# A change to a kernel

A Trainium2 kernel in Tile. Each change is traced through the code before it is run; then its result is given, and at the end why.

## The inputs

From the reference program:

~~~python
D_MODEL = 1024
BATCH = 1
SEQ = 512
DEPTH = 1
DEC_BATCH = 8
DEC_SEQ = 16
PAST_LEN = 128
CHUNK = 64
Q_BLOCK = 2 * CHUNK
H_A = 16
D_HEAD_A = 64
D_A = H_A * D_HEAD_A
H_B = 16
D_HEAD_B = 64
D_B = H_B * D_HEAD_B
W_LORA = 64
A_LORA = 64
C_A = 4 * D_A
C_GATE = 2 * D_MODEL
C_SHIFT = 3 * D_B + W_LORA + A_LORA + D_B
N_IN = C_A + C_GATE + C_SHIFT
B_SPLITS = (D_B, 2 * D_B, 3 * D_B, 3 * D_B + W_LORA, 3 * D_B + W_LORA + A_LORA)
EPS = 1e-6
LNX_EPS = 64e-5
kernel_name = "hybrid_stickbreak_rwkv7_stream_step"
_first_inputs = setup_inputs
_narrow_inputs = setup_inputs
~~~

The reference program's inputs, by name, type and shape:

~~~text
x_prompt: float32 [1, 512, 1024]
x_sample: float32 [8, 16, 1024]
cache_sb_k: float32 [1, 8, 16, 128, 64]
cache_sb_v: float32 [1, 8, 16, 128, 64]
state_shift: float32 [1, 8, 1, 4224]
state_wkv: float32 [1, 8, 16, 64, 64]
norm_g: float32 [1, 1024]
w_in: float32 [1, 1024, 10368]
mu_shift: float32 [1, 4224]
w0: float32 [1, 1024]
w2: float32 [1, 64, 1024]
a0: float32 [1, 1024]
a2: float32 [1, 64, 1024]
k_k: float32 [1, 1024]
k_a: float32 [1, 1024]
r_k: float32 [1, 16, 64]
lnx_g: float32 [1, 1024]
lnx_b: float32 [1, 1024]
w_o_a: float32 [1, 1024, 1024]
w_o_b: float32 [1, 1024, 1024]
w_out: float32 [1, 1024, 1024]
final_norm_g: float32 [1024]
~~~

## The kernel

This version passes the check below. Parts that the changes do not touch are left out, as marked.

~~~python
from contextlib import ExitStack
import numpy as np
import concourse.bass as bass
import concourse.tile as tile
from concourse import mybir
F32 = mybir.dt.float32
F32R = mybir.dt.float32r
BF16 = mybir.dt.bfloat16
AF = mybir.ActivationFunctionType
ALU = mybir.AluOpType
PSUM = bass.MemoryType.PSUM
T = 640
TP = 512
D = 1024
NB = 8
# ... lines 16 to 21 stand in the diff
NSH = 33
CSH = 4224
CONST_COLS = dict(ident=128, maskp=128, masks=128, bones=128, rmask=640, msk4=4)
BF_COLS = ("ident", "mneg", "mnew0", "mnew1")
def make_consts():
# ... lines 27 to 43 left out
    first = np.where(tok < 512, tok % 64 == 0, tok % 16 == 0)
    out["rmask"] = np.broadcast_to(np.where(first, 0.0, 1.0), (128, 640))
    out["msk4"] = ((r[:, None] % 64) // 16 == np.arange(4)[None, :]).astype(float)
    return np.ascontiguousarray(np.concatenate(
        [out[n] for n in CONST_COLS] + [out[n] for n in BF_COLS], axis=1).astype(np.float32))
class Clock:
    LAT = 0.25
    def __init__(self):
        self.free = dict(pe=0.0, act=0.0, dve=0.0, pool=0.0, dma=0.0)
        self.ready = {}
        self.by = {}
        self.used = {}
# ... lines 56 to 61 stand in the diff
            self.used[name] = self.used.get(ring[-bufs], 0.0)
        ring.append(name)
    def replaced(self, tag):
        ring = self.rings.get(tag, [9])
        return ring[-ring[0]] if len(ring) > ring[0] else None
    def bank_at(self, tag):
        return self.used.get(self.replaced(tag), 0.0)
    def wrap(self, eng, obj):
        return _Eng(self, eng, obj)
# ... lines 71 to 90 stand in the diff
    n = 1
    for d in ap.shape[1:]:
        n *= d
    return n
class _Pool:
    def __init__(self, clk, cm, name, bufs):
        self.clk, self.cm, self.name, self.bufs = clk, cm, name, bufs
    def __enter__(self):
        self.p = self.cm.__enter__()
        self.names, self.since = [], self.clk.closed
# ... lines 101 to 110 stand in the diff
        self.clk.bank((self.name, tag or name), bufs or self.bufs, _name(t))
        return t
class _Eng:
    def __init__(self, clk, eng, obj):
        self.clk, self.eng, self.obj = clk, eng, obj
    def __getattr__(self, op):
        f = getattr(self.obj, op)
        def call(*a, **k):
# ... lines 119 to 151 left out
            elif e == "pool":
                d = 0.12 + n * (0.00205 if op == "tensor_tensor" else 0.001)
# ... lines 154 to 160 stand in the diff
class Driver:
    def __init__(self, clk):
        self.clk = clk
        self.streams = []
        self.n = 0
    def spawn(self, gen, prio):
        self.n += 1
        self.streams.append([prio, self.n, [], None, gen])
    def _step(self, s):
# ... lines 170 to 176 left out
        else:
            s[2] = list(y)
    def run(self, main):
# ... lines 180 to 185 stand in the diff
                    if not s[3]():
# ... lines 187 to 191 left out
                if soon is None or at < soon[0]:
                    soon = (at, s)
# ... lines 194 to 211 left out
            assert soon is not None, "streams wait on each other"
            self._step(soon[1])
def body(tc, ins, outs, dbg=None):
    nc = tc.nc
    dbg = dbg or {}
    clk = Clock()
    drv = Driver(clk)
    es = ExitStack()
    def pool(name, bufs=1, side="left", **kw):
        return _Pool(clk, tc.tile_pool(name=name, bufs=bufs, side=side, reuse_waits="tile", **kw),
                     name, bufs)
# ... lines 223 to 226 left out
    def bank(which):
        p, tag = {"g": (psG, "g"), "a": (psA, "a"), "b": (psB, "b"), "c": (psC, "c")}[which]
        t = p.tile([128, 512], F32, tag=tag, name="ps_" + tag)
        clk.bank(tag, {"g": 3, "a": 2, "b": 2, "c": 1}[tag], _name(t))
        return t
    held = set()
    def take(which, *need, hold=False):
        while True:
            yield [which, *need]
            old = clk.replaced(which)
            if old not in held:
                break
            yield lambda: old not in held
        t = bank(which)
        if hold:
            held.add(_name(t))
        return t
    def give(t):
        held.discard(_name(t))
    PE = clk.wrap("pe", nc.tensor)
    mm, tp = PE.matmul, PE.transpose
    act = clk.wrap("act", nc.scalar).activation
# ... lines 249 to 254 stand in the diff
        V.scalar_tensor_tensor(out=out, in0=in0, scalar=scalar, in1=in1, op0=op0, op1=op1)
    def vtt(out, in0, in1, op):
        V.tensor_tensor(out=out, in0=in0, in1=in1, op=op)
    def gtt(out, in0, in1, op):
        G.tensor_tensor(out=out, in0=in0, in1=in1, op=op)
    cpool = es.enter_context(pool("const"))
    wpool = es.enter_context(pool("w", bufs=2))
    xpool_cm = pool("xT", side="right")
    xpool = xpool_cm.__enter__()
    cst = cpool.tile([128, sum(CONST_COLS.values())], F32, name="cst")
    cview, off = {}, 0
    for n, w in CONST_COLS.items():
        cview[n] = cst[:, off:off + w]
        off += w
    ident = cview["ident"]
# ... lines 270 to 273 left out
    shf = cpool.tile([128, 9, NSH], F32, name="shf")
    zero1 = cpool.tile([128, 1], F32, name="zero1")
    MU, W0, A0, KK, KA, RK, LG, LB, NG = 0, 33, 41, 49, 57, 65, 73, 81, 89
    def pcol(base, j, rows=slice(0, 128)):
# ... lines 278 to 292 stand in the diff
        jobs[i].raw = raw
    def wsplit(i):
        if i >= len(jobs):
            return
        j = jobs[i]
        j.hi = wpool.tile([128, 8, 128], F32R, tag="whi", name="whi")
        j.lo = wpool.tile([128, 8, 128], F32R, tag="wlo", name="wlo")
        act(out=j.hi, in_=j.raw, func=AF.Copy)
    def wlow(i):
        if i < len(jobs):
            j = jobs[i]
# ... lines 304 to 311 stand in the diff
            j = jobs[i]
            pre(i + 2)
            if j.gate is not None:
# ... lines 315 to 317 left out
            rl = j.rl() if callable(j.rl) else j.rl
# ... lines 319 to 343 left out
        V.tensor_scalar(out=t, in0=t, scalar1=-0.5, scalar2=1.5, op0=ALU.mult, op1=ALU.add)
# ... lines 345 to 375 left out
            st = sp.tile([128, 5], F32, name="st")
# ... lines 377 to 422 left out
    def mixer(j, get_dst, post=None):
        def cons(half, ps):
            dst = get_dst(half)
            mu, om = pcol(MU, j), omu[:, j:j + 1]
            if half == 0:
                act(out=dst[:, 0:320], in_=ps[:, 0:320], func=AF.Copy, scale=om)
                stt(dst[:, 1:320], ps[:, 0:319], mu, dst[:, 1:320], ALU.mult, ALU.add)
            else:
                act(out=dst[:, 320:640], in_=ps[:, 2:322], func=AF.Copy, scale=om)
                stt(dst[:, 320:512], ps[:, 1:193], mu, dst[:, 320:512], ALU.mult, ALU.add)
                ds = dst[:, 512:640].rearrange("p (b t) -> p b t", b=NB)
                pv = ps[:, 194:322].rearrange("p (b t) -> p b t", b=NB)
                stt(ds[:, :, 1:16], pv[:, :, 0:15], mu, ds[:, :, 1:16], ALU.mult, ALU.add)
                stt(ds[:, :, 0], ssft[:, :, j], mu, ds[:, :, 0], ALU.mult, ALU.add)
                V.tensor_copy(shf[:, :, j], ps[:, 193:322:16])
                if post is not None:
                    post()
        return cons
    rw = {}
    flags = {}
    dr = {}
    drp = es.enter_context(tc.tile_pool(name="dr", bufs=1, space=bass.MemoryType.DRAM))
    def flag(*k):
        return lambda: flags.get(k, False)
    def setf(*k):
        flags[k] = True
    def allf(*ks):
        return lambda: all(flags.get(k, False) for k in ks)
# ... lines 451 to 462 stand in the diff
                dma(out=s0[e * 64:(e + 1) * 64, :, h, :],
# ... lines 464 to 487 stand in the diff
            ps = yield from take("a")
            mm(ps[:, :320], lhsT=cview["bones"], rhs=nrm[:, c], start=True, stop=True)
# ... lines 490 to 506 left out
        G.tensor_copy(wc[:, 8:16], e1s[:, :, 16])
        for q in range(4):
# ... lines 509 to 514 stand in the diff
        G.tensor_scalar(out=nrm, in0=av, scalar1=pcol(KA, p), scalar2=omka[:, p:p + 1],
                        op0=ALU.mult, op1=ALU.add)
# ... lines 517 to 526 left out
        for h in range(2):
# ... lines 528 to 537 left out
                e1s[rs, :, 1:17].rearrange("p (g b) t -> p g b t", g=2), ALU.mult)
            vtt(BK[rs, :, h, :], av[rs].rearrange("p (c t) -> p c t", c=10),
# ... lines 540 to 546 stand in the diff
            n = c1 - c0
            msk = cview["maskp"] if c0 < 8 else cview["masks"]
# ... lines 549 to 559 left out
                yield [H]
        setf("amat", p)
# ... lines 562 to 567 stand in the diff
            ps = yield from take("a")
            pv = ps.rearrange("p (i x) -> p i x", i=4)
# ... lines 570 to 579 left out
        for c0, c1 in ((0, 4), (4, 8), (8, 10)):
            ps = yield from take("a")
            pv = ps.rearrange("p (c x) -> p c x", c=4)
# ... lines 583 to 598 stand in the diff
        for q in range(4):
            rq = slice(32 * q, 32 * q + 32)
# ... lines 601 to 604 left out
        V.transpose(out=INV.rearrange("p t s -> p (t s)"), in_=STG.rearrange("p t u -> p (t u)"))
        yield [INV]
        tmp = inv.tile([128, 256], F32, tag="itmp", name="itmp")
        eng = G
# ... lines 609 to 618 left out
        V.transpose(out=STG.rearrange("p t u -> p (t u)"), in_=INV.rearrange("p t s -> p (t s)"))
        yield [STG]
        for q in range(4):
            rq = slice(32 * q, 32 * q + 32)
            i = q % 2
            src = STG[rq, :, 0:10].rearrange("p t u -> p u t")
            act(out=AB[rq, :, 32 * i:32 * i + 32], in_=src, func=AF.Copy)
        yield [AB]
        V.transpose(out=STG, in_=INV.rearrange("p t s -> p s t"))
# ... lines 628 to 633 stand in the diff
                a = slice(64 * h, 64 * h + 32)
# ... lines 635 to 640 stand in the diff
        yield [Y]
        pst = yield from take("a")
# ... lines 643 to 652 left out
    def samp(p):
        yield flag("prep1", p)
        o = rw[p]
# ... lines 656 to 664 stand in the diff
        for q in range(4):
            tp(ps[:, q * 128:(q + 1) * 128], o["s0r"][:, q].rearrange("p h k -> p (h k)"), ident)
        act(out=S0T.rearrange("p b v -> p (b v)"), in_=ps, func=AF.Copy)
        yield [S0T]
        ps = yield from take("a")
# ... lines 670 to 749 left out
    def sstate(p):
# ... lines 751 to 761 left out
        sn = ch.tile([128, 8, 64], F32, tag="sn", name="sn")
        vtt(sn, psn.rearrange("p (b v) -> p b v", b=8), S0T, ALU.add)
# ... lines 764 to 787 stand in the diff
        rst = ch.tile([128, 10], F32, tag="rst", name="rst")
        rv = ch.tile([128, 10], F32, tag="rv", name="rv")
        rt = ch.tile([128, 10], F32, tag="rt", name="rt")
        V.tensor_scalar_add(out=rv, in0=mv[:, :, 1], scalar1=LNX_EPS)
# ... lines 792 to 794 left out
        V.reciprocal(out=rst, in_=rst)
# ... lines 796 to 799 left out
        yield [S8]
        ps = yield from take("b")
# ... lines 802 to 809 stand in the diff
            ps = yield from take("b")
            pv = ps.rearrange("p (i x) -> p i x", i=4)
# ... lines 812 to 820 left out
        onf, sz = on.rearrange("p i c t -> p (i c t)"), Oa.rearrange("p c v -> p (c v)")
# ... lines 822 to 828 left out
        to_dram(("oB", p), zb)
        setf("post", p)
# ... lines 831 to 837 stand in the diff
                h["sp"] = wpool.tile([128, T], F32, tag="zm", name="sp", bufs=2)
            c = slice(half * 320, half * 320 + 320)
            act(out=h["sp"][:, c], in_=ps[:, :320], func=AF.Copy)
            if half == 1:
                to_dram(key, h["sp"])
        return cons
    def aprep(p):
# ... lines 845 to 863 stand in the diff
        gcopy(o["kh"], o["kT"])
# ... lines 865 to 867 left out
        def token_major(n):
            t = tok[n] = ap["ap1" if n == "k" else "ap2"].tile([128, 5, 128], F32, tag=n + "tok", name=n + "tok")
            for i0, m in ((0, 4), (4, 1)):
                ps = yield from take("b")
                for i in range(m):
                    tp(ps[:, i * 128:(i + 1) * 128], o[n + "T"][:, (i0 + i) * 128:(i0 + i + 1) * 128],
                       ident)
                src = ps[:, 0:m * 128].rearrange("p (i x) -> p i x", i=m)
                if n == "k":
                    V.tensor_copy(t[:, i0:i0 + m, :], src)
                else:
# ... lines 879 to 895 stand in the diff
        gcopy(o["qh"], o["qT"])
# ... lines 897 to 900 left out
        for hh in range(2):
# ... lines 902 to 906 left out
        for g in range(2):
            ps = yield from take("b")
            for i in range(4):
# ... lines 910 to 915 stand in the diff
        if p:
            yield flag("scored", p - 1)
        o = at[p]
        bf = ap["bf"]
        identb, mneg, mnew = bf[:, 0, :], bf[:, 1, :], (bf[:, 2, :], bf[:, 3, :])
# ... lines 921 to 927 stand in the diff
            bt = ap["as2"].tile([128, 512], F32, tag="bt", name="bt", bufs=4)
# ... lines 929 to 971 left out
            wt = ap["as2"].tile([128, 512], F32, tag="wt", name="wt")
            act(out=wt[:, :m * 128], in_=ps[:, :m * 128], func=AF.Copy)
            return wt
        vt, Vp = tok["v"], o["Vp"]
        pob = [None]
        def pv(it, wts):
# ... lines 978 to 980 left out
            if it[0] == "s":
                wt = wts[0].rearrange("p (g e b h t) -> p g e b h t", g=2, e=2, b=4, h=2)
                ov = po[:, 0:128].rearrange("p (b t) -> p b t", b=8)
                for g in range(2):
# ... lines 985 to 987 left out
                    for b in range(4):
                        for h in range(2):
                            mm(ov[RS[h], 4 * g + b, :], lhsT=Vp[:, 4 * g + b, h, :],
# ... lines 991 to 996 stand in the diff
                act(out=sg, in_=sz, func=AF.Sigmoid)
                gtt(sg, sg, sz, ALU.mult)
# ... lines 999 to 1034 left out
    with tc.manual_schedule():
        def col(c):
            return w_in[:, c:c + 128]
        B0 = 6144
        h = {}
        def cons_lat():
            def get(half):
                if half == 0:
                    h["lm"] = tr.tile([128, T], F32, tag="sg", name="latm")
# ... lines 1044 to 1067 stand in the diff
                if half == 0:
                    h["zm"] = wpool.tile([128, T], F32, tag="zm", name="zm", bufs=2)
                return h["zm"]
            def fin():
                to_dram(("zB", p), h["zm"])
# ... lines 1073 to 1084 stand in the diff
                vtt(h["m"][:, d, c], ps[:, :320], h["m"][:, d, c], ALU.mult)
            return cons
# ... lines 1087 to 1089 left out
        def cons_ya(d):
            def cons(half, ps):
                c = slice(half * 320, half * 320 + 320)
                t = h["ga", d][:, c]
                vtt(t, ps[:, :320], t, ALU.mult)
                gtt(t, t, h["m"][:, d, c], ALU.add)
# ... lines 1096 to 1162 stand in the diff
            bft = ap["as2"].tile([128, 512], F32, tag="kp", name="bft", bufs=2)
# ... lines 1164 to 1217 stand in the diff
                dma(out=raws[q], in_=w_out[:, q * 256:(q + 1) * 256].rearrange("(k p) c -> p k c", p=128))
            def osplit(q):
                hi = wo.tile([128, 8, 256], F32R, tag="ohi", name="ohi")
                lo = wo.tile([128, 8, 256], F32R, tag="olo", name="olo")
# ... lines 1222 to 1233 left out
            oload(1)
            drv.spawn(osplits(), 3)
# ... lines 1236 to 1242 stand in the diff
            jk = fin.tile([128, 256], F32, name="jk")
            dma(out=y[:, 0:4, :], in_=ins["x_prompt"][0].rearrange("(i r) d -> r i d", r=128))
# ... lines 1245 to 1247 left out
            for q in range(4):
                hi, lo = split[q]
                for i in range(5):
# ... lines 1251 to 1263 left out
                    if q == 3:
                        rs_ = fin.tile([128, 1], F32, tag="rs", name="rs", bufs=2)
# ... lines 1266 to 1274 left out
                        dst = outs["y_prompt"][0, ts, :] if i < 4 else \
                            outs["y_sample"].rearrange("b t d -> (b t) d")
                        dma(out=dst, in_=y[:, i, :])
        start()
        pers = es1.enter_context(pool("pers", bufs=2))
# ... lines 1280 to 1286 stand in the diff
        G.memset(STG, 0.0)
        drv.run(program())
# ... lines 1289 to 1303 left out
    arrays, ins, outs = {}, {}, {}
# ... lines 1305 to 1309 left out
        ins[name] = nc.dram_tensor(f"in_{name}_dram", a.shape, _mybir.dt.from_np(a.dtype),
                                   kind="ExternalInput").ap()
    for name, shape in _OUTS:
        outs[name] = nc.dram_tensor(f"out_{name}_dram", shape, F32, kind="ExternalOutput").ap()
# ... lines 1314 to 1317 left out
~~~

## The check

Each version is built for the chip and then run in the instruction-level simulator with its race detector on. The run must end, and the outputs must be finite and agree with the reference within bounds. A version can fail by a data race, a semaphore race, a deadlock, NaN or inf, wrong values, a read of memory that it has not written, or a refusal by the build. The simulator fills memory that was never written with NaN and refuses most reads of bytes that still belong to an earlier tile. Tile gives a tile its slot at its first write; tiles of one tag take their slots in the order in which the code first writes them, while other ready work may be reordered; a deadlock over slots is found when the kernel is built.

## Change 1, to the kernel above

~~~diff
--- before.py
+++ after.py
@@ -16,6 +16,7 @@
 ST = 16
 NPAIR = 8
 SLACK = 3.0
+MARGIN = 3.0
 C0 = 0.6065306597126334
 EPS = 1e-6
 LNX_EPS = 64e-5
@@ -56,6 +57,9 @@
         self.rings = {}
         self.closed = 0.0
         self.tbl = None
+        self.last = {}
+        self.near = dict(pe=0.25, act=0.2, dve=0.2, pool=0.15, dma=0.0)
+        self.wire = 0.0
     def bank(self, tag, bufs, name):
         ring = self.rings.setdefault(tag, [bufs])
         if len(ring) > bufs:
@@ -71,20 +75,25 @@
     def at(self, tiles):
         return max([self.bank_at(t) if isinstance(t, (str, tuple)) else self.ready.get(_name(t), 0.0)
                     for t in tiles], default=0.0)
-    def note(self, eng, dur, ins, out, lat=0.0):
+    def note(self, eng, dur, ins, outs, lat=0.0):
         st = self.free[eng]
         for i in ins:
             r = self.ready.get(i)
             if r is not None:
-                st = max(st, r - (self.LAT - 0.05 if self.by.get(i) == eng and eng != "dma" else 0.0))
-        for o in out:
-            st = max(st, self.used.get(o, 0.0))
+                st = max(st, r - (self.near[eng] if self.by.get(i) == eng else 0.0))
+        for o in outs:
+            st = max(st, self.used.get(o, 0.0) - (self.near[eng] if self.last.get(o) == eng else 0.0))
         self.free[eng] = st + dur
-        for o in out:
+        if eng == "dma":
+            self.wire = max(self.wire, st + dur + lat[1]) + lat[0]
+            lat = self.wire + lat[2] - st - dur
+        for o in outs:
             self.ready[o] = st + dur + lat
             self.by[o] = eng
         for o in ins:
-            self.used[o] = max(self.used.get(o, 0.0), st + dur + (lat if eng == "dma" else self.LAT))
+            end = st + dur + (lat if eng == "dma" else self.LAT)
+            if end > self.used.get(o, 0.0):
+                self.used[o], self.last[o] = end, eng
 def _name(ap):
     return ap.tensor.name if hasattr(ap, "tensor") else ap
 def _cols(ap):
@@ -101,10 +110,13 @@
         return self
     def __exit__(self, *a):
         c = self.clk
+        for n in self.names:
+            c.leave(n)
         c.closed = max([c.closed] + [max(c.used.get(n, 0.0), c.ready.get(n, 0.0)) for n in self.names])
         return self.cm.__exit__(*a)
     def tile(self, shape, dtype, name, tag=None, bufs=None):
         kw = dict(bufs=bufs) if bufs else {}
+        self.clk.leave(self.clk.replaced((self.name, tag or name)))
         t = self.p.tile(shape, dtype, tag=tag or name, name=name, **kw)
         self.names.append(_name(t))
         self.clk.used[_name(t)] = self.since
@@ -154,7 +166,9 @@
                 if op == "tensor_copy":
                     d = 0.2 + n * 0.0035
             else:
-                d, lat = 0.47, 2.0 + n * 128 * 4 / 3.6e5
+                d = 0.47
+                run = 2.0 if min(x.shape[-1] for x in aps) < 128 else 1.0
+                lat = (n * out.shape[0] * 4 * run / 3.6e5, 0.65, 0.93)
             self.clk.note(e, d, [_name(x) for x in ins], [_name(out)], lat)
             return r
         return call
@@ -180,6 +194,7 @@
         gate, done, need = None, False, []
         while not done or self.streams:
             now = self.clk.free["pe"]
+            self.each(now)
             best, soon = None, None
             for s in self.streams:
                 if s[3] is not None:
@@ -249,6 +264,15 @@
     V = clk.wrap("dve", nc.vector)
     G = clk.wrap("pool", nc.gpsimd)
     dma = clk.wrap("dma", nc.sync).dma_start
+    stores = []
+    def store(out, in_, key=None):
+        stores.append((_name(in_), out, in_, key))
+    def flush(cond):
+        for e in [e for e in stores if cond(e)]:
+            stores.remove(e)
+            dma(out=e[1], in_=e[2])
+    clk.leave = lambda name: flush(lambda e: e[0] == name)
+    drv.each = lambda now: flush(lambda e: clk.ready.get(e[0], 0.0) + MARGIN <= now)
     def gcopy(out, in_):
         G.tensor_scalar(out=out, in0=in_, scalar1=1.0, scalar2=1.0, op0=ALU.mult, op1=ALU.mult)
     def stt(out, in0, scalar, in1, op0, op1):
@@ -278,15 +302,29 @@
         return prm[rows, base + j:base + j + 1]
     xh = xpool.tile([128, 8, T], F32R, name="xh")
     xl = xpool.tile([128, 8, T], F32R, name="xl")
-    jobs = []
+    jobs, mixed, free, later = [], [], [], []
+    def job(i):
+        while len(jobs) <= i:
+            if mixed and (mixed[0].soon() or not free):
+                jobs.append(mixed.pop(0))
+                if jobs[-1].then is not None:
+                    free.insert(0, jobs[-1].then)
+            elif free:
+                jobs.append(free.pop(0))
+            elif later:
+                jobs.append(later.pop(0))
+            else:
+                return None
+        return jobs[i]
     class Job:
         def __init__(self, src, rh, rl, off2, cons, gate=None, pre=None, mid=None,
-                     part=None):
+                     part=None, soon=None, then=None):
             self.mid, self.part = mid, part
+            self.soon, self.then = soon or (lambda: True), then
             self.src, self.rh, self.rl, self.off2 = src, rh, rl, off2
             self.cons, self.gate, self.pre = cons, gate, pre
     def wload(i):
-        if i >= len(jobs):
+        if job(i) is None:
             return
         raw = wpool.tile([128, 8, 128], F32, tag="raw", name="raw")
         dma(out=raw, in_=jobs[i].src.rearrange("(k p) c -> p k c", p=128))
@@ -304,8 +342,8 @@
             vtt(j.lo, j.raw, j.hi.bitcast(F32), ALU.subtract)
     def gemm_range(i0, i1):
         def pre(i):
-            if i < i1 and jobs[i].pre is not None:
-                jobs[i].pre()
+            if i < i1 and job(i).pre is not None:
+                job(i).pre()
         pre(i0)
         pre(i0 + 1)
         for i in range(i0, i1):
@@ -451,12 +489,13 @@
     RS = (slice(0, 64), slice(64, 128))
     def rwkv_load(p):
         o = rw[p]
-        o["wsl"] = tr.tile([128, 128], F32, tag="wsl", name="wsl", bufs=2)
-        dma(out=o["wsl"][0:64], in_=ins["w2"][0, :, p * 128:(p + 1) * 128])
-        dma(out=o["wsl"][64:128], in_=ins["a2"][0, :, p * 128:(p + 1) * 128])
+        wd = o["wd"] = tr.tile([128, 2, 128], F32, tag="wd", name="wd")
+        for r, n in enumerate(("w2", "a2")):
+            for half in range(2):
+                dma(out=wd[RS[half], r, :], in_=ins[n][0, :, p * 128:(p + 1) * 128])
     def state_load(p):
         o = rw[p]
-        s0 = tr.tile([128, 4, 2, 64], F32, tag="s0r", name="s0r")
+        s0 = ch.tile([128, 4, 2, 64], F32, tag="sn", name="s0r")
         st = ins["state_wkv"][0].rearrange("(q e) h v k -> q e h v k", e=2)
         for e in range(2):
             for h in range(2):
@@ -464,24 +503,38 @@
                     in_=st[:, e, 2 * p + h].rearrange("q v k -> v q k"))
         o["s0r"] = s0
     def prep(p):
-        if p:
-            yield flag("prep1", p - 1)
+        yield flag("rkfree", p - 1) if p else flag("lat")
         o = rw[p]
-        R, K, Vt = o["R"], o["K"], o["V"]
-        wsl = o["wsl"]
+        wd = o["wd"]
+        yield [wd]
+        wh = tr.tile([128, 2, 128], F32R, tag="wh", name="wh")
+        wl = tr.tile([128, 128], F32R, tag="wl", name="wl")
+        act(out=wh, in_=wd, func=AF.Copy)
+        yield [wh]
+        for r in range(2):
+            rs = RS[r]
+            gtt(wl[rs], wd[rs, r, :], wh[rs, r, :].bitcast(F32), ALU.subtract)
+        if p + 1 < NPAIR:
+            rw[p + 1] = {}
+            rwkv_load(p + 1)
         sg = tr.tile([128, T], F32, tag="sg", name="sg")
         av = tr.tile([128, T], F32, tag="av", name="av")
+        yield [wl]
         for r, dst, b in ((0, sg, W0), (1, av, A0)):
             for hf in range(2):
                 ps = yield from take("a")
                 c = slice(hf * 320, hf * 320 + 320)
-                mm(ps[:, :320], lhsT=wsl[RS[r]], rhs=lat[RS[r], c], start=True, stop=True)
+                mm(ps[:, :320], lhsT=wh[:, r, :], rhs=lat[:, r, c], start=True, stop=False)
+                mm(ps[:, :320], lhsT=wl[RS[r]], rhs=lat[RS[r], r, c], start=False, stop=True)
                 act(out=dst[:, c], in_=ps[:, :320], func=AF.Sigmoid, bias=pcol(b, p))
+        yield [sg]
+        V.tensor_tensor_scan(out=sg, data0=cview["rmask"], data1=sg, initial=0.0,
+                             op0=ALU.mult, op1=ALU.add)
+        yield flag("K", p)
+        R, K = o["R"], o["K"]
         yield [K]
         nrm = tr.tile([128, T], F32, tag="nrm", name="nrm")
         act(out=nrm, in_=K, func=AF.Square, scale=pcol(KK, p))
-        V.tensor_tensor_scan(out=sg, data0=cview["rmask"], data1=sg, initial=0.0,
-                             op0=ALU.mult, op1=ALU.add)
         yield [nrm]
         for hf in range(2):
             c = slice(hf * 320, hf * 320 + 320)
@@ -509,6 +562,9 @@
             c = slice(q * 160, q * 160 + 160)
             V.reciprocal(out=nrm[:, c], in_=nrm[:, c])
             yield [nrm]
+        setf("rksoon", p)
+        if p:
+            yield flag("prep1", p - 1)
         kkn = tr.tile([128, T], F32, tag="kkn", name="kkn")
         stt(kkn, K, pcol(KK, p), nrm, ALU.mult, ALU.mult)
         yield [kkn]
@@ -540,7 +596,8 @@
                 E2[rs].rearrange("p (c t) -> p c t", c=10), ALU.mult)
             vtt(BK[rs, :, 1 - h, :], K[rs].rearrange("p (c t) -> p c t", c=10),
                 E2[rs].rearrange("p (c t) -> p c t", c=10), ALU.mult)
-        stt(nrm, R, pcol(RK, p), K, ALU.mult, ALU.mult)
+        rk = kkn
+        stt(rk, R, pcol(RK, p), K, ALU.mult, ALU.mult)
         setf("rkfree", p)
         yield [H, BK]
         for c0, c1 in ((0, 4), (4, 8), (8, 10)):
@@ -562,6 +619,9 @@
         if p > 1:
             yield flag("chain", p - 2)
             yield flag("schain", p - 2)
+        yield flag("V", p)
+        Vt = o["V"]
+        yield [Vt]
         X = o["X"] = pers.tile([128, 10, 2, 64], F32, tag="X", name="X")
         BKt = o["BKt"] = pers.tile([128, 10, 128], F32, tag="BKt", name="BKt")
         for i0, n in ((0, 4), (4, 1)):
@@ -583,16 +643,16 @@
             for c in range(c0, c1):
                 tp(pv[:, c - c0, :], BK[:, c].rearrange("p s t -> p (s t)"), ident)
             act(out=BKt[:, c0:c1, :], in_=pv[:, 0:c1 - c0], func=AF.Copy)
-            yield [nrm]
+            yield [rk]
         for hf in range(2):
             ps = yield from take("a")
             c = slice(hf * 320, hf * 320 + 320)
-            mm(ps[:, :320], lhsT=cview["bones"], rhs=nrm[:, c], start=True, stop=True)
+            mm(ps[:, :320], lhsT=cview["bones"], rhs=rk[:, c], start=True, stop=True)
             vtt(Vt[:, c], ps[:, :320], Vt[:, c], ALU.mult)
         setf("prep1", p)
     def prep2(p):
         if p:
-            yield flag("prep", p - 1)
+            yield flag("solved", p - 1)
         yield flag("amat", p)
         o = rw[p]
         AB = o["AB"]
@@ -628,6 +688,8 @@
         Q = STG
         yield [AB, Q]
         psy = yield from take("a")
+        if p:
+            yield flag("prep", p - 1)
         Y = inv.tile([128, 8, 32], F32, tag="Y", name="Y")
         for c in range(8):
             for h in range(2):
@@ -635,6 +697,7 @@
                 b = slice(64 * h + 32, 64 * h + 64)
                 mm(psy[b, c * 32:(c + 1) * 32], lhsT=AB[a, c, 32:64], rhs=Q[a, :, c],
                    start=True, stop=True)
+        setf("solved", p)
         for h in range(2):
             b = slice(64 * h + 32, 64 * h + 64)
             V.tensor_copy(Y[b].rearrange("p c s -> p (c s)"), psy[b, 0:256])
@@ -656,9 +719,8 @@
         H, X = o["H"], o["X"]
         if p:
             yield flag("samp", p - 1)
+            yield flag("so", p - 1)
         state_load(p)
-        if p:
-            yield flag("schain", p - 1)
         S0T = o["S0T"] = pers1.tile([128, 8, 64], F32, tag="S0T", name="S0T")
         yield [o["s0r"]]
         ps = yield from take("a")
@@ -764,24 +826,25 @@
         give(psn)
         setf("schain", p)
         gtt(sn, sn, wc[:, 8:16].unsqueeze(2).broadcast_to([128, 8, 64]), ALU.mult)
-        yield [sn, ("ch", "so")]
+        yield [sn]
         ps = yield from take("b")
         for q in range(4):
             tp(ps[:, q * 128:(q + 1) * 128],
                sn[:, 2 * q:2 * q + 2, :].rearrange("p b v -> p (b v)"), ident)
-        so = ch.tile([128, 4, 128], F32, tag="so", name="so")
-        act(out=so.rearrange("p q x -> p (q x)"), in_=ps, func=AF.Copy)
+        so = sn.rearrange("p (q e) v -> p q (e v)", q=4)
+        act(out=sn.rearrange("p b v -> p (b v)"), in_=ps, func=AF.Copy)
         dst = outs["wkv_sample"][0].rearrange("(q e) h v k -> q e h v k", e=2)
         for e in range(2):
             for h in range(2):
-                dma(out=dst[:, e, 2 * p + h].rearrange("q v k -> v q k"),
-                    in_=so[e * 64:(e + 1) * 64, :, h * 64:(h + 1) * 64])
+                store(dst[:, e, 2 * p + h].rearrange("q v k -> v q k"),
+                    so[e * 64:(e + 1) * 64, :, h * 64:(h + 1) * 64])
+        setf("so", p)
     def post(p, S8):
         o = rw[p]
         Oa, st6, bv = o["Oa"], o["st6"], o["V"]
         yield allf(("zb", p), *([("post", p - 1)] if p else []))
         zb = ch.tile([128, T], F32, tag="zb", name="zb")
-        dma(out=zb, in_=dr["zB", p])
+        dma(out=zb, in_=fetch("zB", p))
         mv = ch.tile([128, 10, 2], F32, tag="mv", name="mv")
         for c in range(10):
             V.bn_aggr(mv[:, c, :], st6[:, c, :])
@@ -802,8 +865,8 @@
         tp(ps[0:64, 0:128], S8, ident)
         so8 = ch.tile([64, 128], F32, tag="ux", name="so8", bufs=2)
         V.tensor_copy(so8, ps[0:64, 0:128])
-        dma(out=outs["wkv_prompt"][0, 0, 2 * p:2 * p + 2].rearrange("h v k -> v h k"),
-            in_=so8.rearrange("p (h k) -> p h k", h=2))
+        store(outs["wkv_prompt"][0, 0, 2 * p:2 * p + 2].rearrange("h v k -> v h k"),
+            so8.rearrange("p (h k) -> p h k", h=2))
         yield [Oa, ("ch", "on")]
         on = ch.tile([128, 5, 2, 64], F32, tag="on", name="on")
         for i0, n in ((0, 4), (4, 1)):
@@ -831,7 +894,11 @@
     at, ap = {}, {}
     def to_dram(key, t):
         dr[key] = drp.tile([128, T], F32, name="dr_" + "_".join(map(str, key)))
-        dma(out=dr[key], in_=t)
+        store(dr[key], t, key)
+        setf("dr", *key)
+    def fetch(*key):
+        flush(lambda e: e[3] == key)
+        return dr[key]
     def spill(*key):
         def cons(half, ps):
             if half == 0:
@@ -845,19 +912,26 @@
         if p:
             yield flag("aprep", p - 1)
         if p > 1:
-            yield flag("attn", p - 2)
+            yield flag("sc0", p - 2)
         o = at[p] = {}
+        yield allf(*(("dr", n, p) for n in "kqvz"))
         def load(n, pl):
             o[n + "T"] = ap[pl].tile([128, T], F32, tag="kT" if n == "k" else "tk", name=n + "T", bufs=2)
-            dma(out=o[n + "T"], in_=dr[n, p])
-        load("k", "ap2")
-        load("v", "ap1")
-        load("q", "ap1")
-        for n, src, pl in (("Kr", "cache_sb_k", "ap1"), ("Vp", "cache_sb_v", "ap2")):
+            dma(out=o[n + "T"], in_=fetch(n, p))
+        def past(n, src, pl):
             t = ap[pl].tile([128, 8, 2, 64], F32, tag=n, name=n)
             for hh in range(2):
                 dma(out=t[:, :, hh, :], in_=ins[src][0, :, 2 * p + hh].rearrange("b s d -> s b d"))
             o[n] = t
+        load("k", "ap2")
+        load("q", "ap1")
+        past("Kr", "cache_sb_k", "ap1")
+        load("v", "ap1")
+        if p > 1:
+            yield flag("spv", p - 2)
+        past("Vp", "cache_sb_v", "ap2")
+        if p > 1:
+            yield flag("scored", p - 2)
         yield [o["kT"]]
         o["kh"] = ap["ap2"].tile([128, T], F32R, tag="kh", name="kh")
         o["kl"] = ap["ap2"].tile([128, T], F32R, tag="kl", name="kl")
@@ -879,17 +953,10 @@
                     act(out=t[:, i0:i0 + m, :], in_=src, func=AF.Copy)
                 yield []
             yield [t]
-            G.tensor_copy(ap[n + "s"][:, p * 128:(p + 1) * 128], t[:, 4, :])
             for hh in range(2):
-                dma(out=outs[n + "_prompt"][0, 0, 2 * p + hh].rearrange("(i r) d -> r i d", r=128),
-                    in_=t[:, 0:4, hh * 64:(hh + 1) * 64])
-            if p == NPAIR - 1:
-                for b in range(8):
-                    dma(out=outs[n + "_sample"][0, b].rearrange("h t d -> t h d"),
-                        in_=ap[n + "s"][b * 16:(b + 1) * 16, :].rearrange("p (h d) -> p h d", h=16))
-        yield from token_major("k")
-        yield [o["vT"]]
-        yield from token_major("v")
+                store(outs[n + "_prompt"][0, 0, 2 * p + hh].rearrange("(i r) d -> r i d", r=128),
+                    t[:, 0:4, hh * 64:(hh + 1) * 64])
+                store(outs[n + "_sample"][0, :, 2 * p + hh], t[:, 4, hh * 64:(hh + 1) * 64])
         yield [o["qT"]]
         o["qh"] = ap["ap2"].tile([128, T], F32R, tag="qh", name="qh")
         o["ql"] = ap["ap2"].tile([128, T], F32R, tag="ql", name="ql")
@@ -910,6 +977,11 @@
                 tp(ps[:, i * 128:(i + 1) * 128], o["Kr"][:, 4 * g + i].rearrange("p h d -> p (h d)"), ident)
             act(out=KT[:, 4 * g:4 * g + 4, :].rearrange("p b s -> p (b s)"), in_=ps, func=AF.Copy)
             yield []
+        yield from token_major("k")
+        yield [o["vT"]]
+        if p > 1:
+            yield flag("attn", p - 2)
+        yield from token_major("v")
         setf("aprep", p)
     def attn(p):
         yield flag("aprep", p)
@@ -921,7 +993,7 @@
         KT, tok = o["KT"], o["tok"]
         yield [KT, o["qbd"], o["ql"], o["kl"]]
         sz = ap["ap1"].tile([128, T], F32, tag="sz", name="sz")
-        dma(out=sz, in_=dr["z", p])
+        dma(out=sz, in_=fetch("z", p))
         def score(it):
             ps = yield from take("a")
             kp = ap["as2"].tile([128, 512], F32, tag="kp", name="kp", bufs=2)
@@ -991,6 +1063,7 @@
                                rhs=wt[:, g, 0, b, h, :], start=False, stop=True, skip_group_check=True)
                 if p:
                     yield flag("attn", p - 1)
+                setf("spv", p)
                 yield [sz]
                 sg = ap["ap1"].tile([128, T], F32, tag="oAf", name="sg")
                 o["oAf"] = sg
@@ -1044,24 +1117,21 @@
                 return h["lm"]
             def fin():
                 lm = h["lm"]
-                act(out=lat[0:64], in_=lm[0:64], func=AF.Tanh)
-                V.tensor_copy(lat[64:128], lm[64:128])
+                act(out=lm[0:64], in_=lm[0:64], func=AF.Tanh)
+                for r in range(2):
+                    rs, op = RS[r], RS[1 - r]
+                    act(out=lat[rs, r, :], in_=lm[rs], func=AF.Copy)
+                    vtt(lat[op, r, :], lm[rs], lat[rs, r, :].bitcast(F32), ALU.subtract)
+                setf("lat")
             return mixer(24, get, fin)
-        def cons_r(p, n, j, last):
+        def cons_r(p, n, j):
             def get(half):
                 if half == 0:
-                    if n == "R":
-                        rw[p] = {}
-                        rwkv_load(p)
                     pl = pers if n == "V" else tr
                     rw[p][n] = pl.tile([128, T], F32, tag=n, name=n, bufs=3 if n == "V" else None)
                 return rw[p][n]
             def fin():
-                if last:
-                    drv.spawn(prep(p), 3)
-                    drv.spawn(prep2(p), 2)
-                    drv.spawn(samp(p), 2)
-                    drv.spawn(chain(p), 0)
+                setf(n, p)
             return mixer(j, get, fin)
         def cons_zb(p):
             def get(half):
@@ -1073,12 +1143,17 @@
                 setf("zb", p)
             return mixer(25 + p, get, fin)
         def load(key, get):
-            return lambda: dma(out=get(), in_=dr[key])
+            return lambda: dma(out=get(), in_=fetch(*key))
         def sig(get):
             def mid():
                 t = get()
                 act(out=t, in_=t, func=AF.Sigmoid)
             return mid
+        def cons_gb(d):
+            def cons(half, ps):
+                c = slice(half * 320, half * 320 + 320)
+                act(out=h["m"][:, d, c], in_=ps[:, :320], func=AF.Sigmoid)
+            return cons
         def cons_yb(d):
             def cons(half, ps):
                 c = slice(half * 320, half * 320 + 320)
@@ -1096,67 +1171,67 @@
                 gcopy(h["mgh"][:, d, c], t)
                 vtt(h["mgl"][:, d, c], t, h["mgh"][:, d, c].bitcast(F32), ALU.subtract)
             return cons
-        def J(c, cons, gate=None, off2=318):
-            jobs.append(Job(col(c), xh, xl, off2, cons, gate))
-        fill, gates = [], []
+        def J(c, cons, gate=None, off2=318, **kw):
+            return Job(col(c), xh, xl, off2, cons, gate, **kw)
         for p in range(NPAIR):
             for i, n in enumerate("qkvz"):
-                fill.append((1024 * i + 128 * p, (n, p)))
+                free.append(J(1024 * i + 128 * p, spill(n, p), off2=320))
         for d in range(8):
-            gates.append((5120 + 128 * d, ("gB", d)))
+            free.append(J(4096 + 128 * d, spill("gA", d), off2=320))
+        mixed.append(J(B0 + 3072, cons_lat()))
+        for p in range(NPAIR):
+            g1, s1k = ([], []) if p == 0 else ([("rkfree", p - 1)], [("rksoon", p - 1)])
+            g2, s2 = [], list(s1k)
+            if p > 2:
+                g2, s2 = [("post", p - 3)], s2 + [("chain", p - 3)]
+            mixed.append(J(B0 + 128 * p, cons_r(p, "R", p), allf(*g1), soon=allf(*s1k)))
+            mixed.append(J(B0 + 1024 + 128 * p, cons_r(p, "K", 8 + p), soon=allf(*s1k)))
+            mixed.append(J(B0 + 2048 + 128 * p, cons_r(p, "V", 16 + p), allf(*g2), soon=allf(*s2),
+                           then=J(B0 + 3200 + 128 * p, cons_zb(p))))
+        nbm = len(mixed) + NPAIR + len(free)
         for d in range(8):
-            gates.append((4096 + 128 * d, ("gA", d)))
-        J(B0 + 3072, cons_lat())
-        FILL = [2, 3, 3, 3, 3, 3, 3, 12]
-        for p in range(NPAIR):
-            g1 = None if p == 0 else flag("rkfree", p - 1)
-            J(B0 + 128 * p, cons_r(p, "R", p, False), g1)
-            J(B0 + 1024 + 128 * p, cons_r(p, "K", 8 + p, False))
-            J(B0 + 2048 + 128 * p, cons_r(p, "V", 16 + p, True),
-              None if p < 3 else flag("post", p - 3))
-            J(B0 + 3200 + 128 * p, cons_zb(p))
-            for _ in range(FILL[p]):
-                c, key = fill.pop(0)
-                J(c, spill(*key), off2=320)
-        assert not fill
-        nb0 = len(jobs)
-        for c, key in gates:
-            J(c, spill(*key), off2=320)
-        nb1 = len(jobs)
+            later.append(J(5120 + 128 * d, cons_gb(d), off2=320))
+        nb1 = nbm + 8
         for d in range(8):
-            jobs.append(Job(ins["w_o_b"][0][:, 128 * d:128 * d + 128], lambda: h["oBh"],
+            later.append(Job(ins["w_o_b"][0][:, 128 * d:128 * d + 128], lambda: h["oBh"],
                             lambda: h["oBl"], 320, cons_yb(d),
-                            mid=sig(lambda d=d: h["m"][:, d]), part="oB"))
-        nb2 = len(jobs)
+                            part="oB"))
+        nb2 = nb1 + 8
         for d in range(8):
-            jobs.append(Job(ins["w_o_a"][0][:, 128 * d:128 * d + 128], lambda: h["oAh"],
+            later.append(Job(ins["w_o_a"][0][:, 128 * d:128 * d + 128], lambda: h["oAh"],
                             lambda: h["oAl"], 320, cons_ya(d),
                             pre=load(("gA", d), lambda d=d: new_ga(d)),
                             mid=sig(lambda d=d: h["ga", d]), part="oA"))
-        nb3 = len(jobs)
+        nb3 = nb2 + 8
         es1, es2, es3, es4 = (ExitStack() for _ in range(4))
         ob_cm = pool("obhl", side="right")
-        def reload(n, pl, hi, lo, ready=None):
+        def reload(n, pl, bufs, gate, hi, lo, ready=None):
             ts = {}
-            for p in range(8 + 1):
-                if p < 8:
-                    if ready is not None:
-                        yield flag(ready, p)
-                    ts[p] = pl.tile([128, T], F32, tag="rl", name="rl", bufs=2)
-                    dma(out=ts[p], in_=dr[n, p])
-                if p >= 1:
-                    t, q = ts.pop(p - 1), p - 1
-                    yield [t]
-                    act(out=hi[:, q, :], in_=t, func=AF.Copy)
-                    yield [hi]
-                    vtt(lo[:, q, :], t, hi[:, q, :].bitcast(F32), ALU.subtract)
-                    setf(n, q)
+            if n == "oA":
+                yield flag("oB", 7)
+            for p in range(8):
+                if ready is not None:
+                    yield flag(ready, p)
+                for q in range(p, min(8, p + bufs)):
+                    if q not in ts and (ready is None or flags.get((ready, q))):
+                        ts[q] = pl.tile([128, T], F32, tag="rl", name="rl", bufs=bufs)
+                        dma(out=ts[q], in_=fetch(n, q))
+                if gate is not None:
+                    yield gate
+                t = ts[p]
+                yield [t]
+                act(out=h[hi][:, p, :], in_=t, func=AF.Copy)
+                yield [h[hi]]
+                vtt(h[lo][:, p, :], t, h[hi][:, p, :].bitcast(F32), ALU.subtract)
+                setf(n, p)
         def open_attn():
             if ap:
                 return
             es3.close()
             es1.close()
             tr_cm.__exit__(None, None, None)
+            h["m"] = es.enter_context(pool("m")).tile([128, 8, T], F32, name="m")
+            ap["rl"] = es.enter_context(pool("rl"))
             ap["ap2"] = es2.enter_context(pool("ap2", bufs=2))
             ap["ap1"] = es2.enter_context(pool("ap1", bufs=1))
             ap["as2"] = es2.enter_context(pool("as2", bufs=3))
@@ -1164,54 +1239,65 @@
             dma(out=bft, in_=ins["consts"][:, NC:NC + 512])
             ap["bf"] = ap["ap1"].tile([128, 4, 128], BF16, name="bfc")
             V.tensor_copy(ap["bf"].rearrange("p q x -> p (q x)"), bft)
-            for n in "kv":
-                ap[n + "s"] = ap["ap1"].tile([128, D], F32, name=n + "s")
             for p in range(NPAIR):
                 drv.spawn(aprep(p), 3)
                 drv.spawn(attn(p), 2)
+        def open_oa():
+            if "mgh" in h:
+                return
+            es2.close()
+            mgp = es.enter_context(pool("mg"))
+            h["mgh"] = mgp.tile([128, 8, T], F32R, name="mgh")
+            h["mgl"] = mgp.tile([128, 8, T], F32R, name="mgl")
+            oap = es4.enter_context(pool("oA"))
+            h["oAh"] = oap.tile([128, 8, T], F32R, name="oAh")
+            h["oAl"] = oap.tile([128, 8, T], F32R, name="oAl")
+            setf("oahl")
+        def shift_rows():
+            flat = shf.rearrange("p e j -> p (e j)")
+            for q in range(3):
+                ps = yield from take("b")
+                tp(ps[0:99, 0:128], flat[:, q * 99:(q + 1) * 99], ident)
+                t = ap["as2"].tile([99, 128], F32, tag="wt", name="sh")
+                act(out=t, in_=ps[0:99, 0:128], func=AF.Copy)
+                r0 = q * 99
+                if q == 0:
+                    store(outs["shift_prompt"].rearrange("l b o (j c) -> (l b o j) c", c=128), t[0:33])
+                    store(outs["shift_sample"].rearrange("l b o (j c) -> (l b o j) c", c=128)[0:66], t[33:99])
+                else:
+                    store(outs["shift_sample"].rearrange("l b o (j c) -> (l b o j) c", c=128)[r0 - 33:r0 + 66], t)
         def program():
-            yield from gemm_range(0, nb0)
-            for i in range(nb0, nb1):
+            rw[0] = {}
+            rwkv_load(0)
+            for p in range(NPAIR):
+                drv.spawn(prep(p), 3)
+                drv.spawn(prep2(p), 2)
+                drv.spawn(samp(p), 2)
+                drv.spawn(chain(p), 0)
+            for i in range(nbm):
                 if flags.get(("post", 7)):
                     open_attn()
                 yield from gemm_range(i, i + 1)
             yield flag("post", 7)
             open_attn()
+            drv.spawn(shift_rows(), 3)
+            drv.spawn(reload("oB", ap["rl"], 4, flag("obhl"), "oBh", "oBl"), 1)
+            drv.spawn(reload("oA", ap["rl"], 4, flag("oahl"), "oAh", "oAl", "attn"), 1)
+            yield from gemm_range(nbm, nb1)
             xpool_cm.__exit__(None, None, None)
-            mp = es4.enter_context(pool("m", side="right"))
-            h["m"] = mp.tile([128, 8, T], F32, name="m")
-            for d in range(8):
-                load(("gB", d), lambda: h["m"][:, d])()
             obp = ob_cm.__enter__()
             h["oBh"] = obp.tile([128, 8, T], F32R, name="oBh")
             h["oBl"] = obp.tile([128, 8, T], F32R, name="oBl")
-            drv.spawn(reload("oB", ap["ap1"], h["oBh"], h["oBl"]), 1)
-            flat = shf.rearrange("p e j -> p (e j)")
-            for q in range(3):
-                ps = bank("g")
-                tp(ps[0:99, 0:128], flat[:, q * 99:(q + 1) * 99], ident)
-                t = mp.tile([99, 128], F32, tag="sh", name="sh", bufs=2)
-                act(out=t, in_=ps[0:99, 0:128], func=AF.Copy)
-                r0 = q * 99
-                if q == 0:
-                    dma(out=outs["shift_prompt"].rearrange("l b o (j c) -> (l b o j) c", c=128), in_=t[0:33])
-                    dma(out=outs["shift_sample"].rearrange("l b o (j c) -> (l b o j) c", c=128)[0:66], in_=t[33:99])
-                else:
-                    dma(out=outs["shift_sample"].rearrange("l b o (j c) -> (l b o j) c", c=128)[r0 - 33:r0 + 66], in_=t)
-                yield
-            yield from gemm_range(nb1, nb2)
+            setf("obhl")
+            for i in range(nb1, nb2):
+                if flags.get(("attn", NPAIR - 1)):
+                    open_oa()
+                yield from gemm_range(i, i + 1)
+            yield flag("attn", NPAIR - 1)
+            open_oa()
             ob_cm.__exit__(None, None, None)
-            oap = es4.enter_context(pool("oA", side="right"))
-            h["oAh"] = oap.tile([128, 8, T], F32R, name="oAh")
-            h["oAl"] = oap.tile([128, 8, T], F32R, name="oAl")
-            drv.spawn(reload("oA", mp, h["oAh"], h["oAl"], "attn"), 1)
-            yield flag("attn", NPAIR - 1)
-            es2.close()
-            mgp = es.enter_context(pool("mg"))
-            h["mgh"] = mgp.tile([128, 8, T], F32R, name="mgh")
-            h["mgl"] = mgp.tile([128, 8, T], F32R, name="mgl")
-            wo = es.enter_context(pool("wo", bufs=2))
-            h["gp"] = es4.enter_context(pool("gp", bufs=3, side="right"))
+            wo = es.enter_context(pool("wo", bufs=2, side="right"))
+            h["gp"] = es.enter_context(pool("gp", bufs=3, side="right"))
             raws, split = {}, {}
             def oload(q):
                 raws[q] = wo.tile([128, 8, 256], F32, tag="oraw", name="oraw")
@@ -1236,7 +1322,7 @@
             yield from gemm_range(nb2, nb3)
             yield flag("osplit")
             es4.close()
-            fin = es.enter_context(pool("fin", side="right"))
+            fin = es.enter_context(pool("fin"))
             fg = fin.tile([128, D], F32, name="fg")
             y = fin.tile([128, 5, D], F32, name="y")
             ysq = fin.tile([128, 5, 4], F32, name="ysq")
@@ -1280,7 +1366,7 @@
         pers1 = es1.enter_context(pool("pers1", bufs=1))
         ch = es1.enter_context(pool("ch", bufs=1))
         inv = es3.enter_context(pool("inv", bufs=1))
-        lat = pers1.tile([128, T], F32, name="lat")
+        lat = pers1.tile([128, 2, T], F32R, name="lat")
         STG = inv.tile([128, 32, 32], F32, name="STG")
         tr_cm = pool("tr", side="right")
         tr = tr_cm.__enter__()
~~~

### Trace

1. Hunks in order.
 - Clock gains `last`, `near`, `wire`. `note` and the DMA cost change, which alters the emission order chosen by Driver.
 - `_Pool` calls `clk.leave` on exit and before a replacing `tile`; `drv.each` runs every loop.
 - `store`/`flush` defer output DMAs.
 - `job(i)` builds the job order lazily from `mixed`, `free`, `later`.
 - `wsl` becomes `wd`, `wh`, `wl`; `lat` becomes [128,2,T] F32R; `s0r` and `so` move onto tag `sn` of `ch`.
 - New flags: rksoon, K, R, V, lat, solved, so, spv, dr, obhl, oahl; a wait on `sc0` appears.
 - `rk` takes kkn's tile; attention loads and token-major copies move; `ks`/`vs` vanish.
 - gB is computed straight into `m`; pools m, rl, mg, oA, wo, gp, fin are re-sited; shift rows become a stream.

2. Deferred stores: can a tile be overwritten before its DMA is emitted? `self.clk.leave(self.clk.replaced(...))` stands before `self.p.tile`. With bufs=1 the ring is [1,a], so length 2>1 and ring[-1]=a is flushed. With bufs=2 the ring [2,a,b] gives ring[-2]=a. The third allocation therefore emits the store of the first tile before any new write. On closing a pool, `for n in self.names: c.leave(n)` runs before the inner exit. No stored tile is seen rewritten in place after its store: `so` is written by `act` first, and `so8`, `t`, `sp`, `zm` likewise. Closed for the printed stores.

3. DRAM read-back: `to_dram` makes `dr[key]` but may not write it yet. Printed readers use `fetch("zB", p)`, `fetch(n, p)`, `fetch("z", p)`, `fetch(*key)`, `fetch(n, q)`, each flushing `e[3] == key` first. aprep waits on `allf(("dr", n, p) ...)`, set in `to_dram`. Write precedes read in code, so Tile makes the semaphore wait that the Trainium skill demands between a DMA and a dependent DMA.

4. LoRA arithmetic. `wd[RS[half], r]` holds w2 in both halves for r=0 and a2 for r=1. `lat[rs, r]` is the rounded value, `lat[op, r]` the remainder. For r=0: `wh[:,0]` against `lat[:,0]` over 128 rows gives hi·W + lo·W, then `wl[0:64]` against `lat[0:64,0]` adds the weight remainder. For r=1 the halves swap, and `wl[64:128]` meets `lat[64:128,1]`, which is hi. The values are right, and all of `lat` is written before flag `lat`. The flags are start=True then start=False over the same 320 columns, under one bank.
 In `vtt(lat[op, r, :], lm[rs], lat[rs, r, :]...)` both SBUF inputs start at the same partition, so the Trainium skill's VectorE two-quadrant hang does not apply. Only the output shifts. GpSimd's `gtt` touches SBUF only.

5. `wd` has one buffer. `rwkv_load(p+1)` stands after the `act` and both `gtt` reads, so the replacing DMA waits on emitted readers. `rw[p+1] = {}` is made there too; R(p+1) is gated by rkfree(p), which is later in the same generator. For p=0 `program` makes `rw[0]` and loads it.

6. Early start of prep(p) on rkfree(p-1): what does prep(p-1) still read? BK, H and rk. `rk = kkn` leaves nrm free, and kkn(p) is allocated after `yield flag("prep1", p - 1)`. sg, av, wh, wl and nrm have no later printed reader in p-1. Closed for printed lines.

7. Job order: does V(p), gated on post(p-3), ever stand ahead of zb(p-3)? `free.insert(0, then)` puts zb next among free jobs, but soon mixed jobs go first. After V(p) is picked, R(p+1) needs rksoon(p). If R,K,V(p) are adjacent, the lookahead picks two jobs ahead, before K(p)'s consumer sets K, so zb(p) is taken. If V was delayed, R,K(p+1), and even V(p+1) with its zb, may slip in, but R(p+2) needs rksoon(p+1), whose K job is only just queued, so zb(p) likely follows one round late. post is needed three rounds later. Counts: 1+24 mixed, 8 zb, 40 free = 73 = nbm. The 24 later jobs can only follow once the other lists are empty.

8. samp/sstate on tag `sn`: samp(p) waits for so(p-1), set after the stores are queued; `ch.tile(tag="sn")` flushes them, then loads. sstate(p) takes `sn` after the transposes read s0r. `so` as "p q (e v)" has flat index q*128+x, equal to the PSUM columns. S0T(p-1) is read before so(p-1). Closed.

9. prep2(p) starts at solved(p-1), after the psy matmuls that read STG. Lines 643 to 652 are left out; the printed copies of the inverse into AB's diagonal blocks suggest that the last product does not need STG, but this is not shown. `psy` is named before the wait on prep(p-1); its slot comes only at first write, so it holds no bank meanwhile.

10. Space. In the chain phase: removed wsl 1024, s0r 2048, so 2048 = 5120. Added wd 1024, wh 1024, wl 512, lat 2560 = 5120. Even.
 Ending: w 29696, m 20480, rl 10240, mg 40960, oA 40960, wo 49152, gp 7680 = 199168. With cst 4624, shf 1188 and about 1600 of small parameters, that is near 206600 under about 212800. During attention m + rl + ob replaces m + ob with ks, vs, old rl and sh, which is smaller. Pool nesting on each side stays last-in, first-out: tr, xT, obhl, wo on the right; rl above m, then es2, mg, oA, fin on the left.

11. Attention: who sets `sc0`? No printed line does; lines 929 to 971 and 999 to 1034 are left out, and the flag may stand there as `scored` must. If absent, aprep(2) would stop at build. spv(p) is set after the sample product reads Vp, so past("Vp") of p+2 is safe.

12. `store(outs[n + "_sample"][0, :, 2 * p + hh], t[:, 4, ...])` pairs [8,16,64] with [128,64]: equal element counts and order, partition dim leading in SBUF. Whether the builder accepts unequal ranks is not shown.

13. `shift_rows` shares tag `wt` (3 buffers) with attention and is not awaited by `open_oa`. It needs only three banks after all nbm jobs, while attention has eight pairs to run, so it should end first. `reload("oA")` waits on oB 7 and oahl; `reload("oB")` on obhl, set after the tiles exist.

14. Nothing printed fails on its own. The riskiest new access is the deferred store of a reused tile, closed by `self.clk.leave(self.clk.replaced(...))`. What remains open is unseen: sc0 or a slot cycle (a deadlock) first, then the rank mismatch at the build. The forecast is a pass with moderate confidence.

Verdict before the run: it passes the check (chance of passing: 64 in 100).

### Result

The version passed the check.

## Why change 1 passed

A near version deadlocked:

~~~text
DeadlockException: Deadlock detected!
Tile sg_334 (needed by I-348, InstActivation from kernel.py::128) is waiting for a slot of tag 'sg' (without tag= or offset=, a tile's tag is its name) of pool 'tr' (bufs=1); all of that tag's slots are held by latm_311.
Tile raw_442 (needed by I-443, InstDMACopy from kernel.py::128) is waiting for a slot of tag 'raw' (without tag= or offset=, a tile's tag is its name) of pool 'w' (bufs=2); all of that tag's slots are held by raw_280, raw_369.
If the tiles on a line above must be live at the same time, raise bufs= for their tag or give some of them another tag.
  line 1387, in kernel: with _tile.TileContext(nc) as tc:
~~~

From that version to this one (the hunks that bear on the fault; 18 others are left out):

~~~diff
--- before.py
+++ after.py
@@ -494,6 +504,5 @@
         o["s0r"] = s0
     def prep(p):
-        if p:
-            yield flag("rkfree", p - 1)
+        yield flag("rkfree", p - 1) if p else flag("lat")
         o = rw[p]
         wd = o["wd"]
@@ -1111,4 +1123,5 @@
                     act(out=lat[rs, r, :], in_=lm[rs], func=AF.Copy)
                     vtt(lat[op, r, :], lm[rs], lat[rs, r, :].bitcast(F32), ALU.subtract)
+                setf("lat")
             return mixer(24, get, fin)
         def cons_r(p, n, j):
~~~

The tightest place is tag `sg` of pool `tr`, which has one slot and two users: the latent mixer's `latm` (`tr.tile([128, T], F32, tag="sg", name="latm")`) and prep's `sg`. The change spawns `prep(0)` before any job runs, so its first sigmoid could be written in the code while `latm` still has accesses to come. `yield flag("rkfree", p - 1) if p else flag("lat")` prevents that. `setf("lat")` stands after fin's last read of `lm` and last write of `lat`, so `latm` can be released and prep's matmuls read written bytes.

The near version has `if p:` before the wait and no `setf("lat")`, so `prep(0)` waits for nothing from the mixer. Its message fits: `sg_334`, needed by activation I-348, waits for the slot held by `latm_311`. Likely `latm_311` was partly written, and its remaining ScalarE accesses stood behind I-348 in program order; the message does not name them. The blocked `raw_442` is likely a consequence, since the ScalarE splits that read `raw_280` and `raw_369` stood behind I-348 too.

The rule, from the message and the check: a tile of a one-slot tag gets its slot only when the earlier tile is released. Whether `lat` would also have been read unwritten there is not run.

On a chip. No chip run of this version is shown, and a pass in the simulator leaves that open.

The trace in hindsight. The forecast was right. Step 6's list of what prep(p-1) still reads after rkfree, "BK, H and rk", leaves out `Vt`, which `vtt(Vt[:, c], ps[:, :320], Vt[:, c], ALU.mult)` reads there; this does no harm, since that tile is in `pers` with three buffers and prep(p) does not write it. Step 4 came nearest, with "all of `lat` is written before flag `lat`", but it saw only the data order; step 6 checked `sg` against pair p-1 and missed that `latm` shares its single slot. Step 14 therefore ranked the deferred store as riskiest, while the neighbouring run broke at tag `sg`. The recounts hold: 73 jobs, 5120 bytes against 5120, 199168 bytes before constants. The pass settles the doubts on `sc0`, the unequal ranks in step 12, the space in step 10 and a slot cycle. Steps 9 and 11 rested on left-out lines; step 13's "should end first" and step 7's two-job lookahead were guesses.

To carry over. When a stream is spawned earlier than before, list every tile that shares a one-slot tag with its first allocations, under any name, and check that its first write to that slot comes after the last access of the tile holding it.
